# A change to a kernel

A Trainium2 kernel in raw Bass. Each change is traced through the code before it is run; then its result is given, and at the end why.

## The inputs

From the reference program:

~~~python
D_MODEL = 1024
BATCH = 1
SEQ = 1024
DEPTH = 1
CHUNK = 64
Q_BLOCK = 128
EPS = 1e-6
DA_HEADS = 4
DA_HEAD_DIM = 64
DA_V_DIM = 2 * DA_HEAD_DIM
DA_QK = DA_HEADS * 2 * DA_HEAD_DIM
DA_WIDTH = DA_HEADS * DA_V_DIM
GDN_HEADS = 4
GDN_K_DIM = 128
GDN_V_DIM = 128
GDN_QK = GDN_HEADS * GDN_K_DIM
GDN_WIDTH = GDN_HEADS * GDN_V_DIM
CONV_WIDTH = 4
N_BRANCHES = 2
D_IN = 2 * DA_QK + 2 * DA_WIDTH + 2 * GDN_QK + 2 * GDN_WIDTH + 2 * GDN_HEADS + N_BRANCHES * D_MODEL
kernel_name = "hybrid_diffattn_gdn_gated_merge"
_drawn_inputs = setup_inputs
def setup_inputs(seed: int = 0) -> dict:
    key = jax.random.key(seed)
    ks = jax.random.split(key, 16)
    f32 = jnp.float32
    x = jax.random.normal(ks[0], (BATCH, SEQ, D_MODEL), f32)
    norm_w = 1.0 + 0.02 * jax.random.normal(ks[1], (DEPTH, D_MODEL), f32)
    w_in = jax.random.normal(ks[2], (DEPTH, D_MODEL, D_IN), f32) * D_MODEL ** -0.5
    da_q_gain = 1.0 + 0.02 * jax.random.normal(ks[3], (DEPTH, DA_HEAD_DIM), f32)
    da_k_gain = 1.0 + 0.02 * jax.random.normal(ks[4], (DEPTH, DA_HEAD_DIM), f32)
    da_lambda = 0.1 * jax.random.normal(ks[5], (DEPTH, 4, DA_HEAD_DIM), f32)
    da_out_gain = 1.0 + 0.02 * jax.random.normal(ks[6], (DEPTH, DA_V_DIM), f32)
    gdn_conv_w = jax.random.normal(ks[7], (DEPTH, CONV_WIDTH, 2 * GDN_QK + GDN_WIDTH), f32) * CONV_WIDTH ** -0.5
    gdn_a_log = jnp.log(jax.random.uniform(ks[8], (DEPTH, GDN_HEADS), f32, 1.0, 16.0))
    dt = jnp.exp(jax.random.uniform(ks[9], (DEPTH, GDN_HEADS), f32, math.log(1e-3), math.log(1e-1)))
    gdn_dt_bias = dt + jnp.log(-jnp.expm1(-dt))
    gdn_norm_w = 1.0 + 0.02 * jax.random.normal(ks[10], (DEPTH, GDN_V_DIM), f32)
    w_up_da = jax.random.normal(ks[11], (DEPTH, DA_WIDTH, D_MODEL), f32) * DA_WIDTH ** -0.5
    w_up_gdn = jax.random.normal(ks[12], (DEPTH, GDN_WIDTH, D_MODEL), f32) * GDN_WIDTH ** -0.5
    w_out = jax.random.normal(ks[13], (DEPTH, D_MODEL, D_MODEL), f32) * D_MODEL ** -0.5
    return {"x": x, "norm_w": norm_w, "w_in": w_in, "da_q_gain": da_q_gain,
            "da_k_gain": da_k_gain, "da_lambda": da_lambda, "da_out_gain": da_out_gain,
            "gdn_conv_w": gdn_conv_w, "gdn_a_log": gdn_a_log, "gdn_dt_bias": gdn_dt_bias,
            "gdn_norm_w": gdn_norm_w, "w_up_da": w_up_da, "w_up_gdn": w_up_gdn, "w_out": w_out}
def setup_inputs(seed=0):
    import zlib
    import numpy as np
    out = dict(_drawn_inputs(seed))
    spreads = {}
    factors = {'norm_w': 3.653,
     'da_q_gain': 8.0,
     'da_k_gain': 8.0,
     'da_lambda': 3.821,
     'da_out_gain': 8.0,
     'gdn_norm_w': 8.0}
    for name, (base, spread) in spreads.items():
        noise = np.random.default_rng([zlib.crc32(name.encode()), seed]).standard_normal(out[name].shape)
        drawn = base * np.exp(spread * noise) if base else spread * noise
        out[name] = __import__('jax').numpy.asarray(drawn.astype(out[name].dtype))
    for name, factor in factors.items():
        out[name] = (out[name] * factor).astype(out[name].dtype)
    return out
~~~

## The kernel

This version passes the check below. Parts that the changes do not touch are left out, as marked.

~~~python
import math
from contextlib import ExitStack
import concourse.bass as bass
from concourse import mybir
F32 = mybir.dt.float32
F32R = mybir.dt.float32r
ALU = mybir.AluOpType
ACT = mybir.ActivationFunctionType
AX = mybir.AxisListType
P = 128
SEQ, DM = 1024, 1024
NT = SEQ // P
NK = DM // P
HALF = 512
CHUNK = 64
HEADS = 4
HD = 128
SUB = 64
# ... lines 19 to 28 left out
LEVELS = 3
NEG = -1.0e30
class Signal:
    def __init__(self, sem, per=1, lead=0):
        self.sem, self.per, self.lead = sem, per, lead
    def at(self, step, k=None):
        return step * self.per + (self.lead + (self.per if k is None else k))
def hybrid_block(nc, x, norm_w, w_in, da_q_gain, da_k_gain, da_lambda, da_out_gain, conv_w,
                 gdn_a_log, gdn_dt_bias, gdn_norm_w, w_up_da, w_up_gdn, w_out, out):
    ctx = ExitStack()
    with ctx:
        def sig(name, per=1, lead=0):
            return Signal(ctx.enter_context(nc.semaphore(name)), per, lead)
        def sb(scope, name, shape, dt=F32):
            return scope.enter_context(nc.sbuf_tensor(name, shape, dt))
# ... lines 44 to 54 left out
        ident = sb(ctx, "ident", [P, P])
        tri = sb(ctx, "tri", [P, P])
        all_ones = sb(ctx, "all_ones", [P, P])
        vec_rows = sb(ctx, "vec_rows", [64, P])
        vec = sb(ctx, "vec", [P, 64])
        half_conv = sb(ctx, "half_conv", [P, 12, TAPS])
        gain_b = sb(ctx, "gain_b", [P, 1])
        gain_a = sb(ctx, "gain_a", [P, 1])
        gain_qk = sb(ctx, "gain_qk", [P, 1])
        neg_lam = sb(ctx, "neg_lam", [P, 1])
        mask_lhs = sb(ctx, "mask_lhs", [P, P])
        neg_rows = sb(ctx, "neg_rows", [P, CHUNK])
        ones1 = sb(ctx, "ones1", [P, 1])
        token_scalars = sb(ctx, "token_scalars", [P, 8, NT, HEADS])
        a_dt = sb(ctx, "a_dt", [P, 2, HEADS])
        neg_half = sb(ctx, "neg_half", [P, 64])
        lam_rows = sb(ctx, "lam_rows", [P, 4, SUB])
        lam_junk = sb(ctx, "lam_junk", [P, SUB])
        lam_s = sb(ctx, "lam_s", [P, 4])
# ... lines 74 to 84 stand in the diff
        S = sb(scope_ab, "S", [P, HEADS, P])
        masks = sb(scope_ab, "masks", [P, 2, P])
        mask_neg = sb(scope_ab, "mask_neg", [P, P])
        unit = sb(scope_ab, "unit", [P, BLK])
        neg_unit = sb(scope_ab, "neg_unit", [P, 1])
        block_of = sb(scope_ab, "block_of", [P, N_BLK])
        even_odd = sb(scope_ab, "even_odd", [P, 2])
        scope = ExitStack()
        pre = sb(scope, "pre", [P, TAPS - 1 + SEQ])
        acc = sb(scope, "acc", [P, SEQ])
        th = sb(scope, "th", [P, SEQ])
        cw = sb(scope, "cw", [P, TAPS])
        ab_rows = sb(scope, "ab_rows", [8, SEQ])
        ab = sb(scope, "ab", [P, NT, 8])
        qk_st = sb(scope, "qk_st", [P, 2, 8, P])
# ... lines 100 to 105 left out
        scope = ExitStack()
# ... lines 107 to 110 left out
        at = sb(scope, "at", [P, 2, HEADS, P])
# ... lines 112 to 136 left out
        scope = ExitStack()
# ... lines 138 to 144 left out
        k_tok = sb(scope, "k_tok", [P, NT, 2, SUB])
# ... lines 146 to 159 left out
        scope = ExitStack()
# ... lines 161 to 165 left out
        scope = ExitStack()
        x_res = sb(scope, "x_res", [P, NT, DM])
        out_sb = sb(scope, "out_sb", [P, NT, DM])
        scope.close()
        m32 = zv[:, 0:8, :]
        vec_loaded = sig("vec_loaded")
        lam_loaded = sig("lam_loaded")
        ab_loaded = sig("ab_loaded")
        x_loaded = [sig(f"x_loaded{b}", 16) for b in range(NT)]
        consts_ready = sig("consts_ready")
        vec_T = sig("vec_T")
        vec_ready = sig("vec_ready")
        lam_sums = sig("lam_sums")
        lam_exp = sig("lam_exp")
        lam_ready = sig("lam_ready")
        row_sq_dve = sig("row_sq_dve")
# ... lines 182 to 188 stand in the diff
        w_loaded = [sig(f"w_loaded{b}", 16) for b in range(2)]
        w_hi_ready = sig("w_hi_ready")
        w_lo_ready = sig("w_lo_ready", lead=2)
        w_used = sig("w_used", lead=2)
        proj_half0 = sig("proj_half0")
        proj_out = sig("proj_out", 2, lead=2)
        conv_w_ready = sig("conv_w_ready")
        conv_acc = sig("conv_acc", TAPS, lead=TAPS)
        conv_th = sig("conv_th", lead=1)
        conv_done = sig("conv_done", lead=1)
        z_th_ready = sig("z_th_ready")
        z_silu = sig("z_silu", lead=1)
        ab_T = sig("ab_T")
        a2_dve = sig("a2_dve")
        a2_act = sig("a2_act")
# ... lines 204 to 289 left out
        m_hi_ready = sig("m_hi_ready")
        m_lo_ready = sig("m_lo_ready")
        x_res_loaded = sig("x_res_loaded", 16 * NT)
        out_mm = sig("out_mm", NT - 1)
        out_sum = sig("out_sum", NT, lead=NT)
        stored = sig("stored", 16)
        G_AB, G_ZB, G_FILL = 12, 13, 17
        G_QK = G_FILL + 2 * NT - 1
        G_C = G_QK + 2
        LAST_TILES = 3
        G_END = G_C + 4 * (HEADS - 1) + LAST_TILES
        PAIR_D = G_END
        PAIR_E = PAIR_D + NK
        passed = sig("passed")
        def settle(eng):
# ... lines 305 to 311 stand in the diff
        B_AT = {"state": 0, "products": 5, "v_new": 8, "update": 14, "X": 52, "Y4": 57, "X4": 62, "V4": 66, "out": 66,
                "Y5": 70, "X5": 75, "V5": 79, "Y6": 83, "V6": 87}
        def b_place(t, what):
            if t < 0:
                return 0 if what == "products" else B_AT[what] + B_FIRST - B_STEPS
            if t == NT - 1 and what == "out":
                return B_FIRST + t * B_STEPS + B_AT["X"]
            return B_FIRST + t * B_STEPS + B_AT[what]
        def b_events():
            events = []
            for g in range(B_TILES):
                events += [(48 * g + 24, "split", g, 0), (48 * g + 36, "take", g, 0),
                           (48 * g + 48, "take", g, 1), (48 * g + 48, "split", g, 1)]
            return events
        C_START, C_TILE = (24, 16, 8), (6, 5, 4, 3)
# ... lines 327 to 350 left out
        VEC_ROWS = [(0, conv_w[0].rearrange("w (c p) -> (w c) p", p=P)), (48, norm_w[0].rearrange("(k p) -> k p", p=P)),
                    (56, gdn_norm_w), (57, da_out_gain), (58, da_q_gain), (59, da_k_gain)]
# ... lines 353 to 361 left out
        def h_bank(n):
            return n if n < NK else (2 + n - NK if n < NK + 6 else n - NK - 4)
# ... lines 364 to 372 left out
        g_dram_rows = g_dram.ap().rearrange("t h n -> (t h) n")
        gate_b_flat = gate_b[:, :, :].rearrange("p n s -> p (n s)")
        block = ctx.enter_context(nc.Block())
        @block.sync
        def _(sp):
            def load_slab(pair, b, src):
                sp.wait_ge(w_lo_ready.sem, w_lo_ready.at(pair * 2 + (b - 2)))
                settle(sp)
                dst = w_raw[:, b, :]
                if len(src.shape) == 3:
                    dst = dst.rearrange("p (k n) -> p k n", k=src.shape[1])
                sp.dma_start(dst, src).then_inc(w_loaded[b].sem, 16)
            def load_tile(pair, col):
                for b in range(2):
                    load_slab(pair, b, w_in_k[:, 4 * b:4 * b + 4, bass.ds(col, P)])
# ... lines 388 to 398 stand in the diff
            sp.dma_start(a_dt[:, 1, :], gdn_dt_bias.broadcast_to([P, HEADS])).then_inc(ab_loaded.sem, 16)
            with sp.Fori(1, 12) as j:
                load_tile(j, j * P + COL_QB)
            load_tile(G_AB, COL_AB)
            with sp.Fori(0, HEADS) as j:
                load_tile(j + G_ZB, j * P + (COL_QB + 3 * WIDTH))
            def store_gate(t):
                sp.wait_ge(proj_out.sem, proj_out.at(t * 2 + (G_FILL + 1)))
                settle(sp)
                sp.dma_start(gate_dram_flat[bass.ds(t * P, P), :], gate_st[:, :]).then_inc(gate_stored.sem, 16)
            load_tile(G_FILL, COL_VA)
            load_tile(G_FILL + 1, COL_GATE)
            with sp.Fori(1, NT - 1) as t:
                load_tile(t * 2 + G_FILL, t * P + COL_VA)
                store_gate(t - 1)
# ... lines 414 to 418 left out
            with sp.Fori(1, HEADS) as h:
                load_tile(h * 4 + (G_C - 4), h * P + COL_QA)
                load_tile(h * 4 + (G_C - 3), h * P + COL_KA)
                for i in range(2):
                    load_tile(h * 4 + (G_C - 2 + i), h * P + (COL_GATE + DM + (HEADS * i - 1) * P))
            for i in range(2):
                load_tile(G_C + 4 * (HEADS - 1) + i, COL_GATE + DM + (HEADS * i + HEADS - 1) * P)
# ... lines 426 to 429 left out
            def load_gate(j, b):
                sp.wait_ge(gate_stored.sem, gate_stored.at(NT - 2))
                sp.wait_ge(c_y.sem, c_y.at(HEADS * NT - 1))
                sp.wait_ge(d_gated.sem, d_gated.at(j * 2 + (b - 2)))
                settle(sp)
                sp.dma_start(gate_a[:, b, :], gate_dram_flat[bass.ds((j * 2 + b) * P, P), :]).then_inc(gate_loaded[b].sem, 16)
            with sp.Fori(0, NK // 2 - 1) as j:
# ... lines 437 to 442 left out
            for c in range(2):
                for k in range(NK):
                    load_slab(PAIR_E + c * NK // 2 + k // 2, k % 2, w_out_k[:, k, c * HALF:(c + 1) * HALF])
                    for t in {7: [NT - 2, NT - 1]}.get(k, [k - 1] if k else []) if c == 0 else []:
                        sp.wait_ge(w_used.sem, w_used.at(PAIR_E * 2 - 1))
                        sp.wait_ge(d_gated.sem, d_gated.at(NK - 1))
                        sp.dma_start(x_res[:, t, :], x_t[:, t, :]).then_inc(x_res_loaded.sem, 16)
                    if c == 1:
                        sp.wait_ge(out_sum.sem, out_sum.at(0, k + 1))
                        sp.dma_start(out_t[:, k, 0:HALF], out_sb[:, k, 0:HALF]).then_inc(stored.sem, 16)
            for t in range(NT):
                sp.wait_ge(out_sum.sem, out_sum.at(1, t + 1))
                sp.dma_start(out_t[:, t, HALF:DM], out_sb[:, t, HALF:DM]).then_inc(stored.sem, 16)
            sp.wait_ge(stored.sem, stored.at(2 * NT - 1))
        @block.gpsimd
        def _(pool):
            made = [0]
            def link(ins):
                made[0] += 1
                ins.then_inc(consts_ready.sem, 1)
                pool.wait_ge(consts_ready.sem, made[0])
            pool.sem_inc(w_lo_ready.sem, w_lo_ready.lead)
            pool.sem_inc(qk_pow.sem, qk_pow.lead)
            link(pool.memset(ident[:, :], 0.0))
            link(pool.affine_select(out=ident[:, :], in_=ident[:, :], compare_op=ALU.not_equal, fill=1.0,
# ... lines 468 to 478 left out
            assert made[0] == N_CONSTS
# ... lines 480 to 483 left out
            def row_pow(t):
                pool.wait_ge(row_ms_ready.sem, row_ms_ready.at(t))
                pool.tensor_tensor(row_r[:, t:t + 1], row_ms[:, t:t + 1], neg_half[:, 0:1], ALU.pow)\
                    .then_inc(row_r_ready.sem, 1)
# ... lines 488 to 563 left out
                                       neg_half[:, 0:2 * NT], ALU.pow).then_inc(c_r.sem, 1)
                stream("start", 0)
                stream("start", 1)
                for t in range(NT):
                    stream("scores", t)
                    pool.wait_ge(c_oms.sem, c_oms.at(h * NT + t))
                    pool.tensor_tensor(at_s[:, 4:5], at_s[:, 3:4], neg_half[:, 0:1], ALU.pow).then_inc(c_opow.sem, 1)
                    stream("output", t)
            with pool.Fori(0, HEADS - 1) as h:
                head(h, False)
            head(HEADS - 1, True)
            with pool.Fori(0, NK) as p:
                for b in range(2):
                    split_lo(p + (PAIR_D + 1), b)
            with pool.Fori(0, NK - 1) as p:
                for b in range(2):
# ... lines 580 to 589 stand in the diff
            act.sem_inc(c_pT_sb.sem, c_pT_sb.lead)
            act.sem_inc(c_vtok.sem, c_vtok.lead)
            act.sem_inc(st_sq.sem, st_sq.lead)
            def split_hi(pair, b):
                act.wait_ge(w_loaded[b].sem, w_loaded[b].at(pair))
                act.wait_ge(w_used.sem, w_used.at(pair * 2 + (b - 2)))
# ... lines 596 to 632 stand in the diff
            act.activation(lam_s[:, 2:4], lam_s[:, 0:2], ACT.Exp).then_inc(lam_exp.sem, 1)
            def take_bank(dst, g, pair, half, func=ACT.Copy, scale=1.0):
                if half == 0:
                    act.wait_ge(proj_half0.sem, proj_half0.at(g))
                else:
                    act.wait_ge(w_used.sem, w_used.at(pair * 2 + 1))
                n = dst.shape[0]
                settle(act)
                act.activation(dst, PS[0:n, half, :], func, scale=scale).then_inc(proj_out.sem, 1)
            def conv_tile(g):
                split_hi(g + 1, 0)
                act.wait_ge(conv_acc.sem, conv_acc.at(g - 1))
                for half in range(2):
                    at = TAPS - 1 + half * HALF
                    take_bank(pre[:, at:at + HALF], g, g, half)
# ... lines 648 to 660 left out
            act.activation(log1p[:, 2, :, :], log1p[:, 1, :, :], ACT.Exp, scale=-1.0).then_inc(a2_act.sem, 1)
            act.activation(log1p[:, 7, :, :], ab[:, :, HEADS:2 * HEADS], ACT.Exp, scale=-1.0).then_inc(a2_act.sem, 1)
            def z_tile(j):
                split_hi(j + (G_ZB + 1), 0)
                for half in range(2):
# ... lines 666 to 668 left out
                    act.activation(sq8[:, half, :, :].rearrange("p c d -> p (c d)"), banks(2 + 2 * half), ACT.Square)\
# ... lines 670 to 676 left out
                act.activation(th[:, :], zv_flat[:, bass.ds(j * SEQ, SEQ)], ACT.Tanh, scale=0.5).then_inc(z_th_ready.sem, 1)
# ... lines 678 to 712 left out
            def decay_row(t):
# ... lines 714 to 720 left out
                act.activation(egl[:, t % 2, :], qd[:, :, P - 1], ACT.Copy).then_inc(eg_ready.sem, 1)
                if t + 1 < NT:
                    load_grow(t + 1)
            def take_X(t):
                act.wait_ge(x0_T.sem, x0_T.at(t))
                act.activation(X[:, :, :], bank4(2), ACT.Copy).then_inc(x0_ready.sem, 1)
            def take_Y(t, n):
                act.wait_ge(y_mm.sem, y_mm.at(t, n))
                rows = slice(CHUNK, P) if n == LEVELS else slice(0, P)
                act.activation(Y[rows, :], PS[rows, 3, 0:HEADS * CHUNK], ACT.Copy).then_inc(y_ready.sem, 1)
            def take_V(t, n):
                act.wait_ge(v_mm.sem, v_mm.at(t, n))
                level = 3 + n
                act.activation(halves(V[:, :, :], level, 1), halves(bank4(5), level, 1), ACT.Copy).then_inc(v_ready.sem, 1)
            def take_corner(t):
                act.wait_ge(v_mm.sem, v_mm.at(t, LEVELS))
                act.activation(V[0:CHUNK, :, CHUNK:P], PS[0:CHUNK, 4, 0:HEADS * CHUNK].rearrange("p (h n) -> p h n", h=HEADS),
                               ACT.Copy, scale=-1.0).then_inc(v_ready.sem, 1)
            def scaled_k(t):
# ... lines 740 to 742 left out
                for h in range(HEADS):
                    act.activation(k_tail[:, t % 2, h, :], bank4(2)[:, h, :], ACT.Copy, scale=token_scalars[:, 4, t, h:h + 1])\
                        .then_inc(kv_scaled.sem, 1)
            def scaled_v(t):
# ... lines 747 to 751 left out
                for h in range(HEADS):
                    act.activation(v_in[:, h, :], bank4(3)[:, h, :], ACT.Copy, scale=token_scalars[:, 2, t, h:h + 1])\
                        .then_inc(kv_scaled.sem, 1)
            def take_v_new(t):
# ... lines 756 to 758 left out
                act.activation(v_new[:, :, :], bank4(7), ACT.Copy).then_inc(vnew_ready.sem, 1)
            def out_squares(t):
                act.wait_ge(o_mm.sem, o_mm.at(t))
                for h in range(HEADS):
                    if h == 0 and t > 0:
                        act.wait_ge(on_T.sem, on_T.at(t - 1))
                    act.activation(on_b[:, h, :], bank4(6)[:, h, :], ACT.Square, accum_out=o_ss[:, h:h + 1])\
# ... lines 766 to 804 left out
            def head(h, last):
# ... lines 806 to 820 left out
                for s in (1, 0):
                    act.wait_ge(c_kT1.sem, c_kT1.at(h, 2 - s))
                    act.activation(qk_sq[:, s, :], banks(4 - 2 * s), ACT.Square).then_inc(c_sq.sem, 1)
                act.wait_ge(c_z.sem, h + 1)
                settle(act)
                act.activation(z_th[:, :], zv_flat[:, bass.ds(h * SEQ + 8 * SEQ, SEQ)], ACT.Tanh, scale=0.5)\
# ... lines 827 to 830 left out
                act.activation(v_tok[:, :, :].rearrange("p t d -> p (t d)"), banks(6), ACT.Copy).then_inc(c_vtok.sem, 1)
                act.wait_ge(c_kT2.sem, c_kT2.at(h))
                act.activation(k_hi[:, :], banks(2), ACT.Copy, scale=gain_qk[:, 0:1]).then_inc(c_kT.sem, 1)
                def exps(t):
# ... lines 835 to 838 left out
                    for m in range(2):
                        act.activation(prob[:, m, 0:n], banks(2 + 2 * m)[:, 0:n], ACT.Exp, bias=nm[:, m:m + 1],
                                       scale=r_qk[:, 0, t, m:m + 1], accum_out=l_sum[:, m:m + 1]).then_inc(c_p.sem, 1)
                exps(0)
                stream("start", 1)
                for t in range(NT):
# ... lines 845 to 848 left out
                    act.activation(probT[:, 0:t + 1, :].rearrange("p t d -> p (t d)"), banks(6)[:, 0:n], ACT.Copy)\
# ... lines 850 to 854 left out
                    act.activation(o_junk[:, :], PS[:, 6, 0:P], ACT.Square, accum_out=at_s[:, 0:1]).then_inc(c_oss.sem, 1)
# ... lines 856 to 861 left out
            for i, half, k in Y_ORDER:
                toks = slice(half * HALF, (half + 1) * HALF)
                act.activation(y_hi[:, 4 * i + k, toks], zv[:, (8, 0)[i] + k, toks], ACT.Copy).then_inc(yhi_ready.sem, 1)
            def round_m(n):
                act.wait_ge(d_gated.sem, d_gated.at(n))
                settle(act)
                act.activation(h_hi_flat[:, bass.ds(n * SEQ, SEQ)], zv_flat[:, bass.ds(n * SEQ, SEQ)], ACT.Copy, scale=0.5)\
                    .then_inc(m_hi_ready.sem, 1)
            split_hi(PAIR_D + 1, 0)
            split_hi(PAIR_D + 1, 1)
            with act.Fori(1, NK) as n:
                split_hi(n + (PAIR_D + 1), 0)
                round_m(n - 1)
                split_hi(n + (PAIR_D + 1), 1)
            act.wait_ge(d_gated.sem, d_gated.at(NK - 1))
            act.activation(h_hi[:, NK - 1, :], m32[:, NK - 1, :], ACT.Copy, scale=0.5).then_inc(m_hi_ready.sem, 1)
            with act.Fori(0, NK - 1) as p:
                for b in range(2):
                    split_hi(p + (PAIR_E + 1), b)
        @block.tensor
        def _(pe):
            pe.sem_inc(w_used.sem, w_used.lead)
            for s_ in (c_kT1, c_pT, c_o, st_T):
                pe.sem_inc(s_.sem, s_.lead)
# ... lines 886 to 909 stand in the diff
                yield None
                pe.matmul(dst, w, lo, start=False, stop=False)
                yield None
                mm = pe.matmul(dst, lo_w, hi, start=False, stop=last)
                yield mm
            def projection(g, pair, first=False):
                order = [(0, 0), (1, 0), (0, 1), (1, 1)] if first else [(0, 0), (0, 1), (1, 0), (1, 1)]
                for kh, half in order:
                    pe.wait_ge(w_lo_ready.sem, w_lo_ready.at(pair * 2 + kh))
                    if kh == 0:
                        pe.wait_ge(proj_out.sem, proj_out.at(g - 1, half + 1))
                    for k in range(4):
                        if first:
                            pe.wait_ge(h_lo_ready.sem, h_lo_ready.at(half * NK + 4 * kh + k))
                        cols = slice(k * P, (k + 1) * P)
                        toks = slice(half * HALF, (half + 1) * HALF)
                        steps = three_passes(PS[:, half, :], w_hi[:, kh, cols], w_lo[:, kh, cols],
                                             h_hi[:, 4 * kh + k, toks], h_lo[:, 4 * kh + k, toks],
                                             kh == 0 and k == 0, kh == 1 and k == 3)
                        for mm in steps:
                            if mm is not None and k == 3:
                                if half == 1:
                                    mm.then_inc(w_used.sem, 1)
                                elif kh == 1:
                                    mm.then_inc(proj_half0.sem, 1)
                            yield
            def whole(steps):
                for _ in steps:
                    pass
            def take(steps, n):
# ... lines 940 to 954 stand in the diff
                fill = projection(j + G_ZB, j + G_ZB)
                take(fill, 12)
                if between is not None:
                    between()
                take(fill, 14)
                for b in range(2):
                    pe.wait_ge(st_ready.sem, st_ready.at(j * 2 + b))
                    pe.wait_ge(st_sq.sem, st_sq.at(j * 2 + (b - 2)))
                    for c in range(8):
                        last = pe.transpose(PS[:, 2 + 2 * b + c // 4, (c % 4) * P:(c % 4 + 1) * P], qk_st[:, b, c, :], ident[:, :])
                    last.then_inc(st_T.sem, 1)
                    take(fill, 6 if b == 0 else 48)
            def ab_transposes():
                pe.wait_ge(proj_out.sem, proj_out.at(G_AB))
                for t in range(NT):
                    last = pe.transpose(PS[:, 6, t * 8:(t + 1) * 8], ab_rows[:, t * P:(t + 1) * P], ident[0:8, 0:8])
# ... lines 971 to 997 left out
            def products(t):
# ... lines 999 to 1004 left out
                each_head(lambda h: pe.transpose(bank4(2)[:, h, :], k(h), ident[:, :]), kv_T)
                each_head(lambda h: pe.transpose(bank4(3)[:, h, :], v(h), ident[:, :]), kv_T)
# ... lines 1007 to 1029 left out
            def out_transpose(t):
# ... lines 1031 to 1033 left out
                each_head(lambda h: pe.transpose(bank4(7)[:, h, :], on_b[:, h, :], ident[:, :]), on_T)
            def first_X(t):
                pe.wait_ge(v0_ready.sem, v0_ready.at(t))
                pe.wait_ge(kv_scaled.sem, kv_scaled.at(t, HEADS))
                each_head(lambda h: pe.transpose(bank4(2)[:, h, :], V[:, h, :], ident[:, :]), x0_T)
# ... lines 1039 to 1055 left out
            def level_V(t, n):
                pe.wait_ge(x_ready.sem, x_ready.at(t, n))
                each_head(lambda h: pe.transpose(bank4(5)[:, h, :], X[:, h, :], ident[:, :]), v_mm)
# ... lines 1059 to 1104 left out
            def qk_transposes(h):
                pe.wait_ge(c_p.sem, c_p.at(h * NT - 1))
                pe.wait_ge(proj_out.sem, proj_out.at(h * 4 + (G_C - 3)))
                for s in (1, 0):
                    for t in range(NT):
                        mm = pe.transpose(PS[:, 4 - 2 * s + t // 4, (t % 4) * P:(t % 4 + 1) * P],
                                          qk_raw[:, s, t * P:(t + 1) * P], ident[:, :])
                    mm.then_inc(c_kT1.sem, 1)
            def out_transpose(st):
                pe.wait_ge(c_on.sem, c_on.at(st))
                pe.transpose(PS[:, 7, 0:P], on_a[:, :], ident[:, :]).then_inc(c_oT.sem, 1)
            def head(h, last):
# ... lines 1117 to 1120 left out
                for t in range(NT):
                    mm = pe.transpose(PS[:, 6 + t // 4, (t % 4) * P:(t % 4 + 1) * P], v_st[:, t * P:(t + 1) * P], ident[:, :])
                mm.then_inc(c_vT.sem, 1)
                take(fill, start[1])
                pe.wait_ge(c_ktok.sem, c_ktok.at(h))
                for t in range(NT):
                    mm = pe.transpose(PS[:, 2 + t // 4, (t % 4) * P:(t % 4 + 1) * P],
                                      k_tok[:, t, :, :].rearrange("p s d -> p (s d)"), ident[:, :])
                mm.then_inc(c_kT2.sem, 1)
# ... lines 1130 to 1133 left out
                def scores(t):
                    n = (t + 1) * P
                    q_cols = slice(t * P, (t + 1) * P)
                    rows = [slice(m * SUB, (m + 1) * SUB) for m in range(2)]
                    pe.wait_ge(c_p.sem, c_p.at(h * NT + t - 1, 2))
                    for at in range(0, n, HALF):
                        to = min(at + HALF, n)
                        for q, k, first in ((q_hi, k_hi, True), (q_hi, k_lo, False), (q_lo, k_hi, False)):
                            for m in range(2):
                                pe.matmul(PS[:, 2 + 2 * m + at // HALF, 0:to - at], q[rows[m], q_cols], k[rows[m], at:to],
                                          start=first, stop=False, skip_group_check=True)
                    end = (n - 1) % HALF + 1
                    for m in range(2):
                        pe.matmul(PS[:, 2 + 2 * m + (n - 1) // HALF, end - CHUNK:end], mask_lhs[rows[m], :],
                                  neg_rows[rows[m], :], start=False, stop=True, skip_group_check=True)\
                            .then_inc(c_s.sem, 1)
                scores(0)
                for t in range(NT):
# ... lines 1152 to 1163 left out
                    for k in range(t + 1):
                        mm = pe.transpose(PS[:, 6 + k // 4, (k % 4) * P:(k % 4 + 1) * P], prob_c[:, k * P:(k + 1) * P], ident[:, :])
                    mm.then_inc(c_pT.sem, 1)
                    take(fill, tile[2])
                    pe.wait_ge(c_pT_sb.sem, c_pT_sb.at(st))
                    for k in range(t + 1):
                        mm = pe.matmul(PS[:, 6, 0:P], probT[:, k, :], v_tok[:, k, :], start=(k == 0), stop=(k == t))
                    mm.then_inc(c_o.sem, 1)
# ... lines 1172 to 1185 left out
            with pe.Fori(0, NK) as n:
                for i in range(2):
                    pe.wait_ge(w_lo_ready.sem, w_lo_ready.at(n * 2 + (PAIR_D * 2 + i)))
                    for half in range(2):
                        pe.wait_ge(d_gated.sem, d_gated.at(n - 1, 1 + half + 2 * i))
                        for k in range(4):
                            pe.wait_ge(ylo_ready.sem, ylo_ready.at(Y_ORDER.index((i, half, k))))
                            cols, toks = slice(k * P, (k + 1) * P), slice(half * HALF, (half + 1) * HALF)
                            for mm in three_passes(PS[:, 2 + 2 * i + half, :], w_hi[:, i, cols], w_lo[:, i, cols],
                                                   y_hi[:, 4 * i + k, toks], y_lo[:, 4 * i + k, toks], k == 0, k == 3):
                                if mm is not None and k == 3:
                                    mm.then_inc((d_up if half == 0 else w_used).sem, 1)
            pe.wait_ge(proj_out.sem, proj_out.at(G_END - 1))
            with pe.Fori(0, 2) as c:
                for k in range(NK):
# ... lines 1201 to 1204 left out
                    for t in order:
# ... lines 1206 to 1212 left out
                        mm = pe.matmul(PS[:, t, :], h_lo[:, k, toks], w_hi[:, b, :], start=False, stop=(k == NK - 1))
                        if t == order[-1]:
                            mm.then_inc(w_used.sem, 1)
                        elif k == NK - 1:
                            mm.then_inc(out_mm.sem, 1)
        @block.vector
        def _(dve):
            for s_ in (conv_acc, conv_done, z_silu, c_z, c_ms, st_sum, c_pc, c_on, c_y, d_gated, out_sum):
                dve.sem_inc(s_.sem, s_.lead)
            def channel_parameters():
                dve.wait_ge(vec_T.sem, 1)
                dve.tensor_copy(vec[:, 0:60], PS[:, 7, 0:60]).then_inc(vec_ready.sem, 1)
                dve.wait_ge(vec_ready.sem, 1)
                dve.tensor_scalar(half_conv[:, :, :].rearrange("p c w -> p w c"),
                                  vec[:, 0:48].rearrange("p (w c) -> p w c", c=12), 0.5, None, ALU.mult).then_inc(vec_ready.sem, 1)
                dve.tensor_scalar(gain_b[:, :], vec[:, 56:57], 0.5, None, ALU.mult).then_inc(vec_ready.sem, 1)
                dve.tensor_scalar(gain_a[:, :], vec[:, 57:58], 0.5 * (1.0 - LAMBDA_INIT), None, ALU.mult).then_inc(vec_ready.sem, 1)
                dve.scalar_tensor_tensor(out=gain_qk[:, :], in0=vec[:, 58:59], scalar=SUB ** -0.5, in1=vec[:, 59:60],
                                         op0=ALU.mult, op1=ALU.mult).then_inc(vec_ready.sem, 1)
            def square_rows(t):
# ... lines 1233 to 1244 stand in the diff
                dve.wait_ge(h_hi_ready.sem, h_hi_ready.at(n))
                dve.scalar_tensor_tensor(out=h_lo[:, k, toks], in0=PS[:, h_bank(n), :], scalar=vec[:, 48 + k:49 + k],
                                         in1=h_hi[:, k, toks].bitcast(F32), op0=ALU.mult, op1=ALU.subtract)\
# ... lines 1248 to 1268 stand in the diff
                    dve.wait_ge(lam_sums.sem, 1)
                dve.tensor_tensor_reduce(lam_junk[:, :], lam_rows[:, 2 * i, :], lam_rows[:, 2 * i + 1, :], 1.0, 0.0,
                                         ALU.mult, ALU.add, lam_s[:, i:i + 1]).then_inc(lam_sums.sem, 1)
            dve.wait_ge(lam_exp.sem, 1)
            dve.tensor_tensor(neg_lam[:, :], lam_s[:, 3:4], lam_s[:, 2:3], ALU.subtract).then_inc(lam_ready.sem, 1)
            dve.wait_ge(lam_ready.sem, 1)
            dve.tensor_scalar(neg_lam[:, :], neg_lam[:, :], -LAMBDA_INIT, None, ALU.add).then_inc(lam_ready.sem, 1)
            dve.wait_ge(consts_ready.sem, N_CONSTS)
            dve.reduce_sum(unit[:, :], ident[:, :].rearrange("p (b i) -> p i b", i=BLK), AX.X).then_inc(units_ready.sem, 1)
            dve.reduce_sum(block_of[:, :], ident[:, :].rearrange("p (b i) -> p b i", i=BLK), AX.X).then_inc(units_ready.sem, 1)
            dve.tensor_scalar(mask_neg[:, :], tri[:, :], -1.0, -NEG, ALU.add, ALU.mult).then_inc(units_ready.sem, 1)
            dve.wait_ge(units_ready.sem, 3)
            dve.tensor_scalar(neg_unit[:, :], unit[:, 0:1], -1.0, None, ALU.mult).then_inc(units_ready.sem, 1)
            dve.reduce_sum(even_odd[:, :], block_of[:, :].rearrange("p (q e) -> p e q", e=2), AX.X).then_inc(units_ready.sem, 1)
            dve.wait_ge(h_lo_ready.sem, h_lo_ready.at(2 * NK - 1))
            dve.memset(pre[:, 0:TAPS - 1], 0.0).then_inc(pre_zero.sem, 1)
            dve.wait_ge(pre_zero.sem, 1)
            dve.wait_ge(vec_ready.sem, 5)
            with dve.Fori(0, 12) as c:
# ... lines 1288 to 1292 left out
                for tap in range(TAPS):
                    src = pre[:, tap:tap + SEQ]
                    if tap == 0:
                        ins = dve.tensor_scalar(acc[:, :], src, cw[:, 0:1], None, ALU.mult)
                    else:
                        dve.wait_ge(conv_acc.sem, conv_acc.at(c, tap))
                        ins = dve.scalar_tensor_tensor(out=acc[:, :], in0=src, scalar=cw[:, tap:tap + 1], in1=acc[:, :],
                                                       op0=ALU.mult, op1=ALU.add)
                    ins.then_inc(conv_acc.sem, 1)
                dve.wait_ge(conv_th.sem, conv_th.at(c))
                dve.scalar_tensor_tensor(out=conv_flat[:, bass.ds(c * SEQ, SEQ)], in0=th[:, :], scalar=1.0, in1=acc[:, :],
                                         op0=ALU.add, op1=ALU.mult).then_inc(conv_done.sem, 1)
# ... lines 1305 to 1309 left out
            def z_tile(j):
                for b in range(2):
# ... lines 1312 to 1316 left out
                    dve.tensor_scalar(qk_ms[:, b, :], qk_ms[:, b, :], EPS, None, ALU.add).then_inc(st_sum.sem, 1)
                dve.wait_ge(z_th_ready.sem, z_th_ready.at(j))
                z = zv_flat[:, bass.ds(j * SEQ, SEQ)]
                dve.scalar_tensor_tensor(out=z, in0=th[:, :], scalar=1.0, in1=z, op0=ALU.add, op1=ALU.mult)\
# ... lines 1321 to 1335 left out
            link(dve.tensor_tensor(L[0], ab[:, :, 0:HEADS], bc(a_dt[:, 1, :]), ALU.add))
# ... lines 1337 to 1340 left out
            link(dve.tensor_scalar(L[3], L[2], 2.0, None, ALU.add))
# ... lines 1342 to 1344 left out
            link(dve.tensor_scalar(L[5], L[4], 2.0 / 15, 2.0 / 13, ALU.mult, ALU.add))
            for n in (11, 9, 7, 5, 3, 1):
                link(dve.tensor_tensor(L[5], L[5], L[4], ALU.mult))
                link(dve.tensor_scalar(L[5], L[5], 2.0 / n, None, ALU.add))
            link(dve.tensor_tensor(L[5], L[5], L[3], ALU.mult))
            link(dve.scalar_tensor_tensor(out=L[5], in0=L[0], scalar=0.0, in1=L[5], op0=ALU.max, op1=ALU.add))
            link(dve.scalar_tensor_tensor(out=T[6], in0=L[5], scalar=-1.0, in1=bc(a_dt[:, 0, :]), op0=ALU.mult, op1=ALU.mult))
            assert done[0] == A2_G, done[0]
            link(dve.tensor_scalar(L[6], L[7], 1.0, None, ALU.add))
# ... lines 1354 to 1386 left out
            def rest(t):
                dve.wait_ge(kv_scaled.sem, kv_scaled.at(t))
                dve.wait_ge(ks_mm.sem, ks_mm.at(t))
                for h in range(HEADS):
                    dve.scalar_tensor_tensor(out=r_in[:, h, :], in0=bank4(7)[:, h, :], scalar=scalar(3, t, h), in1=v_in[:, h, :],
                                             op0=ALU.mult, op1=ALU.add).then_inc(r_ready.sem, 1)
# ... lines 1393 to 1395 left out
            def triangles(t):
# ... lines 1397 to 1408 left out
                dve.scalar_tensor_tensor(out=u_diag[:, :, :], in0=u_quad[:, :, BLK:2 * BLK], scalar=even_odd[:, 1:2],
                                         in1=u_diag[:, :, :], op0=ALU.mult, op1=ALU.add).then_inc(u_diag_ready.sem, 1)
# ... lines 1411 to 1417 left out
            def first_column(t):
# ... lines 1419 to 1422 left out
                dve.scalar_tensor_tensor(out=v_diag[:, :, 1:BLK], in0=u_rows[0][:, :, :], scalar=neg_unit[:, 0:1],
                                         in1=unit[:, 1:BLK].unsqueeze(1).broadcast_to([P, HEADS, BLK - 1]),
                                         op0=ALU.mult, op1=ALU.add).then_inc(v_diag_ready.sem, 1)
# ... lines 1426 to 1441 left out
            def carried(t):
                dve.wait_ge(s_mm.sem, s_mm.at(t))
                if t > 0:
                    dve.wait_ge(sg_ready.sem, sg_ready.at(t))
                    dve.tensor_tensor(S[:, :, :], Sg[:, :, :], bank4(7), ALU.add).then_inc(s_ready.sem, 1)
                else:
                    dve.tensor_copy(S[:, :, :], bank4(7)).then_inc(s_ready.sem, 1)
            def out_mean(t):
# ... lines 1450 to 1455 left out
                dve.tensor_scalar(o_ms[:, :], o_ms[:, :], 1.0 / HD, EPS, ALU.mult, ALU.add).then_inc(o_ms_ready.sem, 1)
# ... lines 1457 to 1501 left out
            def head(h):
# ... lines 1503 to 1507 left out
                for s in (1, 0):
                    dve.wait_ge(c_sq.sem, c_sq.at(h, 2 - s))
                    ms = r_ms[:, s, :, :].rearrange("p t s -> p (t s)")
                    dve.reduce_sum(ms, qk_sq[:, s, :].rearrange("p (n d) -> p n d", d=SUB), AX.X).then_inc(c_ms.sem, 1)
                    dve.wait_ge(c_ms.sem, c_ms.at(h, 3 - 2 * s))
                    dve.tensor_scalar(ms, ms, 1.0 / SUB, EPS, ALU.mult, ALU.add).then_inc(c_ms.sem, 1)
                dve.wait_ge(c_r.sem, c_r.at(h, 1))
                dve.wait_ge(c_kT1.sem, c_kT1.at(h))
                dve.tensor_tensor(k_tok[:, :, :, :], banks(2).rearrange("p (t s d) -> p t s d", s=2, d=SUB),
                                  r_qk[:, 1, :, :].unsqueeze(3).broadcast_to([P, NT, 2, SUB]), ALU.mult)\
# ... lines 1518 to 1520 left out
                dve.scalar_tensor_tensor(out=z, in0=z_th[:, :], scalar=1.0, in1=z, op0=ALU.add, op1=ALU.mult)\
# ... lines 1522 to 1536 left out
                def combine(t):
# ... lines 1538 to 1549 left out
                    dve.scalar_tensor_tensor(out=prob_c[:, 0:n], in0=prob[:, 1, 0:n], scalar=at_s[:, 8:9],
                                             in1=prob[:, 0, 0:n], op0=ALU.mult, op1=ALU.add).then_inc(c_pc.sem, 1)
                maxima(0)
                combine(0)
                for t in range(NT):
# ... lines 1555 to 1561 left out
                    dve.tensor_scalar(at_s[:, 3:4], at_s[:, 2:3], EPS, None, ALU.add).then_inc(c_oms.sem, 1)
# ... lines 1563 to 1588 left out
            def merge(n, gates_b):
# ... lines 1590 to 1592 left out
                for i, g in enumerate((g_a, g_b)):
                    if i == 0 and n < NK - 1:
                        dve.wait_ge(gate_loaded[n % 2].sem, gate_loaded[n % 2].at(n // 2))
                    for half in range(2):
# ... lines 1597 to 1600 left out
                        dve.scalar_tensor_tensor(out=g[half], in0=g[half], scalar=1.0, in1=PS[:, 2 + 2 * i + half, :],
                                                 op0=ALU.add, op1=ALU.mult).then_inc(d_gated.sem, 1)
                    if i == 0 and n > 0:
                        m_rest(n - 1)
                for half in range(2):
                    dve.wait_ge(d_gated.sem, d_gated.at(n, 3 + half))
                    dve.tensor_tensor(zv_flat[:, bass.ds(n * SEQ + half * HALF, HALF)], g_a[half], g_b[half], ALU.add)\
# ... lines 1608 to 1612 left out
            for c in range(2):
                for t in range(NT):
# ... lines 1615 to 1619 left out
                    dve.tensor_tensor(out_sb[:, t, cols], PS[:, t, :], x_res[:, t, cols], ALU.add).then_inc(out_sum.sem, 1)
_INS = ["x", "norm_w", "w_in", "da_q_gain", "da_k_gain", "da_lambda", "da_out_gain", "gdn_conv_w",
        "gdn_a_log", "gdn_dt_bias", "gdn_norm_w", "w_up_da", "w_up_gdn", "w_out"]
def kernel(**inputs):
# ... lines 1624 to 1628 left out
    for name in _INS:
        a = _np.ascontiguousarray(inputs[name])
        arrays[f"in_{name}"] = a
        args.append(nc.dram_tensor(f"in_{name}", a.shape, F32, kind="ExternalInput").ap())
    args.append(nc.dram_tensor("out_0", (1, SEQ, DM), F32, kind="ExternalOutput").ap())
# ... lines 1634 to 1636 left out
~~~

## The check

Each version is built for the chip and then run in the instruction-level simulator with its race detector on. The run must end, and the outputs must be finite and agree with the reference within bounds. A version can fail by a data race, a semaphore race, a deadlock, NaN or inf, wrong values, a read of memory that it has not written, or a refusal by the build. The simulator fills memory that was never written with NaN and refuses most reads of bytes that still belong to an earlier tile.

## Change 1, to the kernel above

~~~diff
--- before.py
+++ after.py
@@ -74,11 +74,11 @@
         PS = ctx.enter_context(nc.psum_tensor("PS", [P, 8, HALF], F32))
         scope = ExitStack()
         x_in = sb(scope, "x_in", [P, NT, DM])
-        diag_r = sb(scope, "diag_r", [P, NT, P])
         row_sq = sb(scope, "row_sq", [P, NT])
         row_ms = sb(scope, "row_ms", [P, NT])
         row_r = sb(scope, "row_r", [P, NT])
         sq_junk = sb(scope, "sq_junk", [P, 2, DM])
+        act_junk = sb(scope, "act_junk", [P, 1])
         scope.close()
         scope_ab = ExitStack()
         conv_out = sb(scope_ab, "conv_out", [P, 12, SEQ])
@@ -182,7 +182,9 @@
         row_sq_act = sig("row_sq_act")
         row_ms_ready = sig("row_ms_ready")
         row_r_ready = sig("row_r_ready")
-        diag_ready = sig("diag_ready")
+        x_scaled = sig("x_scaled")
+        table_ready = sig("table_ready")
+        norm_loaded = sig("norm_loaded")
         xT_ready = sig("xT_ready")
         h_hi_ready = sig("h_hi_ready")
         h_lo_ready = sig("h_lo_ready")
@@ -305,7 +307,7 @@
             eng.sem_inc(passed.sem, 1)
         A2_ABS, A2_G, A2_DECAY, A2_ALL = 4, 24, 28, 34
         N_CONSTS, N_UNITS = 11, 5
-        WARM = 10
+        WARM = 14
         Y_ORDER = [(i, half, k) for i in range(2) for half in range(2) for k in range(4)]
         B_TILES = 2 * NT + 1
         B_FIRST, B_STEPS = 122, 90
@@ -388,11 +390,17 @@
             sp.sem_inc(gate_stored.sem, gate_stored.lead)
             def load_x(t):
                 sp.dma_start(x_in[:, t, :], x_rows[t * P:(t + 1) * P, :]).then_inc(x_loaded[t].sem, 16)
+            def load_vec(row, col, src):
+                sp.dma_start(vec_rows[row:row + src.shape[0], col:col + src.shape[1]], src).then_inc(vec_loaded.sem, 16)
             for t in range(NT // 2):
                 load_x(t)
             load_tile(0, COL_QB)
             for t in range(NT // 2, NT):
                 load_x(t)
+            for row, rows in VEC_ROWS:
+                load_vec(row, 0, rows)
+            for row, rows in ((58, da_q_gain), (59, da_k_gain)):
+                load_vec(row, SUB, rows)
             sp.dma_start(lam_rows[:, :, :].rearrange("p a b -> p (a b)"),
                           da_lambda.rearrange("o a b -> o (a b)").broadcast_to([P, 4 * SUB])).then_inc(lam_loaded.sem, 16)
             sp.dma_start(a_dt[:, 0, :], gdn_a_log.broadcast_to([P, HEADS])).then_inc(ab_loaded.sem, 16)
@@ -580,10 +588,9 @@
                     split_lo(p + (PAIR_E + 1), b)
         @block.scalar
         def _(act):
-            for row, src in VEC_ROWS:
-                act.dma_start(vec_rows[row:row + src.shape[0], 0:src.shape[1]], src).then_inc(vec_loaded.sem, 16)
-            for row, src in ((58, da_q_gain), (59, da_k_gain)):
-                act.dma_start(vec_rows[row:row + 1, SUB:P], src).then_inc(vec_loaded.sem, 16)
+            act.dma_start(vec[:, 48:56], norm_w[0].rearrange("(k p) -> p k", p=P)).then_inc(norm_loaded.sem, 16)
+            act.wait_ge(consts_ready.sem, 1)
+            act.activation(act_junk[:, :], ident[:, 0:1], ACT.Square).then_inc(table_ready.sem, 1)
             act.sem_inc(proj_out.sem, proj_out.lead)
             act.sem_inc(conv_th.sem, conv_th.lead)
             act.sem_inc(c_p.sem, c_p.lead)
@@ -596,37 +603,26 @@
                 act.activation(w_hi[:, b, :], w_raw[:, b, :], ACT.Copy).then_inc(w_hi_ready.sem, 1)
             def square_rows(t):
                 act.wait_ge(x_loaded[t].sem, x_loaded[t].at(0))
-                act.activation(sq_junk[:, 1, :], x_in[:, t, :], ACT.Square, accum_out=row_sq[:, t:t + 1])\
+                act.activation(sq_junk[:, t % 2, :], x_in[:, t, :], ACT.Square, accum_out=row_sq[:, t:t + 1])\
                     .then_inc(row_sq_act.sem, 1)
-                act.wait_ge(row_sq_act.sem, row_sq_act.at(t // 2))
-            def diagonal(t):
-                act.wait_ge(row_r_ready.sem, row_r_ready.at(t))
-                act.activation(diag_r[:, t, :], ident[:, :], ACT.Copy, scale=row_r[:, t:t + 1]).then_inc(diag_ready.sem, 1)
             def round_h(n):
                 half, k = n // NK, n % NK
                 act.wait_ge(xT_ready.sem, xT_ready.at(n))
                 if n == 0:
-                    act.wait_ge(vec_ready.sem, 1)
+                    act.wait_ge(norm_loaded.sem, 16)
                 act.activation(h_hi[:, k, half * HALF:(half + 1) * HALF], PS[:, h_bank(n), :], ACT.Copy,
                                scale=vec[:, 48 + k:49 + k]).then_inc(h_hi_ready.sem, 1)
-            square_rows(1)
-            diagonal(0)
-            diagonal(1)
-            square_rows(3)
-            diagonal(2)
-            diagonal(3)
+            for t in range(1, NT // 2):
+                if t == 3:
+                    act.wait_ge(row_sq_act.sem, row_sq_act.at(0))
+                square_rows(t)
             for b in range(2):
                 split_hi(0, b)
-            square_rows(5)
-            for n in range(NK):
-                round_h(n)
-                if n == 1:
-                    square_rows(7)
-                    diagonal(4)
-                    diagonal(5)
-                if n == 2:
-                    diagonal(6)
-                    diagonal(7)
+            for t in range(NT // 2, NT):
+                act.wait_ge(row_sq_act.sem, row_sq_act.at(t - 3))
+                square_rows(t)
+                round_h(2 * (t - NT // 2))
+                round_h(2 * (t - NT // 2) + 1)
             for n in range(NK, 2 * NK):
                 round_h(n)
             act.wait_ge(lam_sums.sem, 2)
@@ -886,24 +882,21 @@
             pe.wait_ge(consts_ready.sem, 2)
             for n in range(WARM):
                 pe.matmul(PS[:, n % 2, 0:P], ident[:, :], ident[:, :], start=True, stop=True)
-            def scaled_transpose(t, n):
+            def transpose_x(t, n):
                 half, k = n // NK, n % NK
-                return pe.matmul(PS[:, h_bank(n), (t % 4) * P:(t % 4 + 1) * P], x_in[:, t, k * P:(k + 1) * P],
-                                 diag_r[:, t, :], start=True, stop=True)
+                return pe.transpose(PS[:, h_bank(n), (t % 4) * P:(t % 4 + 1) * P], x_in[:, t, k * P:(k + 1) * P], ident[:, :])
             def first_half():
                 for t in range(NT // 2):
-                    pe.wait_ge(diag_ready.sem, diag_ready.at(t))
-                    if t == 0:
-                        pe.wait_ge(vec_ready.sem, 1)
+                    pe.wait_ge(x_scaled.sem, x_scaled.at(t))
                     for k in range(NK):
-                        mm = scaled_transpose(t, k)
+                        mm = transpose_x(t, k)
                         if t == NT // 2 - 1:
                             mm.then_inc(xT_ready.sem, 1)
             def second_half(k):
-                pe.wait_ge(diag_ready.sem, diag_ready.at(NT - 1))
+                pe.wait_ge(x_scaled.sem, x_scaled.at(NT - 1))
                 pe.wait_ge(h_lo_ready.sem, h_lo_ready.at(k + 2))
                 for t in range(NT // 2, NT):
-                    mm = scaled_transpose(t, NK + k)
+                    mm = transpose_x(t, NK + k)
                 mm.then_inc(xT_ready.sem, 1)
             def three_passes(dst, w, lo_w, hi, lo, first, last):
                 pe.matmul(dst, w, hi, start=first, stop=False)
@@ -940,15 +933,16 @@
                 for _ in range(n):
                     next(steps, None)
             first_tile = projection(0, 0, first=True)
-            pe.wait_ge(vec_loaded.sem, 16 * (len(VEC_ROWS) + 2))
-            pe.transpose(PS[:, 7, 0:60], vec_rows[0:60, :], ident[0:60, 0:60]).then_inc(vec_T.sem, 1)
-            pe.wait_ge(consts_ready.sem, N_CONSTS)
             first_half()
             take(first_tile, 6)
             for k in range(NK):
                 take(first_tile, 3)
                 second_half(k)
             whole(first_tile)
+            pe.wait_ge(consts_ready.sem, N_CONSTS)
+            pe.wait_ge(vec_loaded.sem, 16 * (len(VEC_ROWS) + 2))
+            pe.wait_ge(h_lo_ready.sem, h_lo_ready.at(2 * NK - 1))
+            pe.transpose(PS[:, 7, 0:60], vec_rows[0:60, :], ident[0:60, 0:60]).then_inc(vec_T.sem, 1)
             with pe.Fori(1, G_ZB) as g:
                 whole(projection(g, g))
             def z_tile(j, between=None):
@@ -1233,12 +1227,15 @@
                 dve.wait_ge(x_loaded[t].sem, x_loaded[t].at(0))
                 dve.tensor_tensor_reduce(sq_junk[:, 0, :], x_in[:, t, :], x_in[:, t, :], 1.0, 0.0, ALU.mult, ALU.add,
                                          row_sq[:, t:t + 1]).then_inc(row_sq_dve.sem, 1)
-                dve.wait_ge(row_sq_dve.sem, row_sq_dve.at(t // 2))
+                dve.wait_ge(row_sq_dve.sem, row_sq_dve.at(0))
             def mean_square(t):
-                if t % 2:
-                    dve.wait_ge(row_sq_act.sem, row_sq_act.at(t // 2))
+                if t > 0:
+                    dve.wait_ge(row_sq_act.sem, row_sq_act.at(t - 1))
                 dve.tensor_scalar(row_ms[:, t:t + 1], row_sq[:, t:t + 1], 1.0 / DM, EPS, ALU.mult, ALU.add)\
                     .then_inc(row_ms_ready.sem, 1)
+            def scale_rows(t):
+                dve.wait_ge(row_r_ready.sem, row_r_ready.at(t))
+                dve.tensor_scalar(x_in[:, t, :], x_in[:, t, :], row_r[:, t:t + 1], None, ALU.mult).then_inc(x_scaled.sem, 1)
             def rest_of_h(n):
                 half, k = n // NK, n % NK
                 toks = slice(half * HALF, (half + 1) * HALF)
@@ -1248,21 +1245,18 @@
                     .then_inc(h_lo_ready.sem, 1)
             square_rows(0)
             mean_square(0)
+            for t in range(NT // 2):
+                scale_rows(t)
+                mean_square(t + 1)
+            for n in range(NK):
+                rest_of_h(n)
+                if n % 2 == 0:
+                    scale_rows(NT // 2 + n // 2)
+                    if n < 6:
+                        mean_square(NT // 2 + 1 + n // 2)
+            for n in range(NK, 2 * NK):
+                rest_of_h(n)
             channel_parameters()
-            mean_square(1)
-            square_rows(2)
-            mean_square(2)
-            mean_square(3)
-            square_rows(4)
-            mean_square(4)
-            mean_square(5)
-            rest_of_h(0)
-            rest_of_h(1)
-            square_rows(6)
-            mean_square(6)
-            mean_square(7)
-            for n in range(2, 2 * NK):
-                rest_of_h(n)
             dve.wait_ge(lam_loaded.sem, 16)
             for i in range(2):
                 if i:
~~~

### Trace

1. The diff, in order.
- Allocation: `diag_r` goes; `act_junk` [P,1] arrives in the scope of `x_in`.
- Semaphores: `diag_ready` goes; `x_scaled`, `table_ready`, `norm_loaded` arrive.
- `WARM` goes from 10 to 14 (banks 0 and 1).
- Sync queue: `load_vec` now fills `vec_rows`.
- Scalar start: a DMA fills `vec[:, 48:56]`; after `consts_ready` 1, a Square reads `ident[:, 0:1]`.
- Scalar: squares for tiles 1 to 7, into `sq_junk[:, t % 2, :]`; the diagonals are gone; `round_h(0)` waits on `norm_loaded`.
- Tensor: a plain transpose of scaled `x_in`; the `vec_rows` transpose moves after the first tile.
- Vector: one square (tile 0), `scale_rows` in place, `channel_parameters` last.

2. Space. `diag_r` held 8 x 128 x 4 = 4096 bytes per partition and `act_junk` adds a few, so the scope shrinks.

3. Are the `vec_rows` writes whole? `load_vec(row, 0, rows)` writes rows 0 to 59; rows 58 and 59 get columns 0:64, then `load_vec(row, SUB, rows)` gives columns 64:128. That makes 6 + 2 DMAs, and the tensor queue waits for 16 * (6 + 2) = 128, the full count. Closed by that wait.

4. Who writes `vec[:, 48:56]` before it is read? The DMA with `norm_loaded` does. `round_h(0)` waits for 16. `rest_of_h(n)` waits on `h_hi_ready.at(n)`, which follows that wait. Later `channel_parameters` rewrites `vec[:, 0:60]` after `vec_T`, whose transpose follows `h_lo_ready.at(15)` = 16, so every earlier reader on both engines has finished. The layout `(k p) -> p k` puts norm_w[k*128+p] in column 48+k, the same values that the transpose gives. The last dim has stride 128, which the Trainium skill's DMA page describes as one descriptor per element: slow, but it lowers.

5. Bank 7 for the moved transpose: h_bank gives bank 7 to n = 7 and n = 13. Both are consumed before `h_lo_ready` reaches 16. Closed. `h_bank(14)` = 2 is written in `second_half(6)` after `h_lo_ready.at(8)` = 9, so n = 8 (bank 2) has been read.

6. Do the counts of the row statistics agree? Tile 0 is squared on the vector queue with wait `row_sq_dve.at(0)` = 1. Tile t > 0 is the t-th scalar increment, and `mean_square(t)` waits `row_sq_act.at(t - 1)` = t: tile 1 waits 1, tile 4 waits 4, tile 7 waits 7. `scale_rows(t)` waits `row_r_ready.at(t)`, which lies downstream of that square, so the in-place write of `x_in[:, t, :]` comes after the scalar read. The transposes wait on `x_scaled`: first half t+1, second half 8. Ordered.

7. Can the chain lock? Vector: scale 0 to 3 interleaved with mean 1 to 4. Mean 4 needs scalar square 4, which stands before `round_h(0)`. `scale_rows(4)` follows `rest_of_h(0)`; mean 5 needs square 5, issued after `round_h(1)`, which needs only the first transposes. At the end `scale_rows(7)` follows `rest_of_h(6)`, needing `round_h(6)`, issued after square 7. `second_half(0)` needs `x_scaled` 8 and `h_lo_ready` 3. No cycle appears in the printed lines; the gpsimd placement of `row_pow` among its splits is left out.

8. Is `ident` stable when the new scalar Square reads it? The gpsimd queue runs `link(pool.memset(ident...))`: this raises `consts_ready` to 1 and gpsimd waits for 1. Next comes `link(pool.affine_select(out=ident[:, :], in_=ident[:, :], ... fill=1.0`, raising it to 2. The scalar queue has `act.wait_ge(consts_ready.sem, 1)` and then reads `ident[:, 0:1]`. The same value 1 releases both the scalar read and the gpsimd rewrite. The affine_select covers all of `ident`, column 0 included, and waits for nothing from the scalar engine: `table_ready` has no printed waiter. The tensor queue, by contrast, waits for `consts_ready` 2. So the read and the write of `ident[:, 0:1]` are unordered. The result is junk and either value is finite, yet the overlap is a read-write race.

9. Are the two `sq_junk` slots still private to one engine? Before, vector used slot 0 and scalar used slot 1. Now the scalar loop for t = 1, 2, 3 writes slots 1, 0, 1. Vector `square_rows(0)` writes `sq_junk[:, 0, :]` after `x_loaded[0]`. Scalar t = 2 writes `sq_junk[:, 0, :]` after `x_loaded[2]` only; the sole extra wait is at t == 3, on `row_sq_act`. Nothing on the scalar queue before t = 2 depends on `row_sq_dve`. A second unordered pair, write against write. DMA completion order does not help: the Trainium skill's DMA page says completion is not FIFO per issuing engine, and the load of tile 2 does not imply that the vector op ended in any case.

10. Scalar against itself: t = 3 reuses slot 1 after `row_sq_act` 1 (tile 1 done); t = 4 reuses slot 0 after 2 (tile 2 done); t = 7 reuses slot 1 after 5 (tile 5 done). These close.

11. Operand legality: the vector `tensor_scalar` on `x_in` with a [P,1] scalar is in SBUF, and the transpose is fp32 into fp32 PSUM, 128 columns inside one bank. Fine.

12. Weighing. The arithmetic, counts and PSUM banks hold. Two pairs lack an order: the scalar Square of `ident[:, 0:1]` against the gpsimd affine_select, released by the same increment and so met within the first instructions; and the vector and scalar writes to `sq_junk[:, 0, :]`. Neither corrupts the output, since both results are scratch, but the race detector judges the accesses. The forecast is a data race, on `ident` first.

Verdict before the run: it fails with a data race (chance of passing: 4 in 100).

### Result

The version was refused by the build.

~~~text
ValueError: Your last dimension for in_norm_w ap.ap=[[1, 128], [128, 8]] isn't contiguous! This results in O(n) DMAs for 1 element each. Fix or silence with `dma_start(..., allow_slow_non_contiguous=True)` or `with nc.allow_non_contiguous_dma(reason=...)`, which add [1, 1] padding
  line 1628, in kernel: hybrid_block(nc, *args)
  line 589, in hybrid_block: @block.scalar
  line 591, in _: act.dma_start(vec[:, 48:56], norm_w[0].rearrange("(k p) -> p k", p=P)).then_inc(norm_loaded.sem, 16)
~~~

## Trying a fix

The build refuses the new scalar DMA into `vec[:, 48:56]`. Its source `"(k p) -> p k"` has the pattern [[1, 128], [128, 8]]: the last dimension steps 128 elements, so each of the 1024 values is a separate run. Step 4 saw that stride but took it as accepted. A repair can load norm_w contiguously, yet keep it ahead of the late `vec_rows` transpose. Eight contiguous rows, an early tensor transpose into bank 7 and a scalar copy do this; the first half must then wait for the copy, since n = 7 writes bank 7. No other printed DMA uses that pattern. Steps 8 and 9 name two races which the refusal hid: the Square needs `consts_ready` 2, and scalar tile 2 needs `row_sq_dve` 1 before writing slot 0.

~~~diff
--- before.py
+++ after.py
@@ -80,4 +80,5 @@
         sq_junk = sb(scope, "sq_junk", [P, 2, DM])
         act_junk = sb(scope, "act_junk", [P, 1])
+        norm_rows = sb(scope, "norm_rows", [NK, P])
         scope.close()
         scope_ab = ExitStack()
@@ -186,4 +187,6 @@
         table_ready = sig("table_ready")
         norm_loaded = sig("norm_loaded")
+        norm_T = sig("norm_T")
+        norm_ready = sig("norm_ready")
         xT_ready = sig("xT_ready")
         h_hi_ready = sig("h_hi_ready")
@@ -589,7 +592,8 @@
         @block.scalar
         def _(act):
-            act.dma_start(vec[:, 48:56], norm_w[0].rearrange("(k p) -> p k", p=P)).then_inc(norm_loaded.sem, 16)
-            act.wait_ge(consts_ready.sem, 1)
+            act.dma_start(norm_rows[:, :], norm_w[0].rearrange("(k p) -> k p", p=P)).then_inc(norm_loaded.sem, 16)
+            act.wait_ge(consts_ready.sem, 2)
             act.activation(act_junk[:, :], ident[:, 0:1], ACT.Square).then_inc(table_ready.sem, 1)
+            act.wait_ge(table_ready.sem, 1)
             act.sem_inc(proj_out.sem, proj_out.lead)
             act.sem_inc(conv_th.sem, conv_th.lead)
@@ -610,11 +614,15 @@
                 act.wait_ge(xT_ready.sem, xT_ready.at(n))
                 if n == 0:
-                    act.wait_ge(norm_loaded.sem, 16)
+                    act.wait_ge(norm_ready.sem, 1)
                 act.activation(h_hi[:, k, half * HALF:(half + 1) * HALF], PS[:, h_bank(n), :], ACT.Copy,
                                scale=vec[:, 48 + k:49 + k]).then_inc(h_hi_ready.sem, 1)
             for t in range(1, NT // 2):
+                if t == 2:
+                    act.wait_ge(row_sq_dve.sem, row_sq_dve.at(0))
                 if t == 3:
                     act.wait_ge(row_sq_act.sem, row_sq_act.at(0))
                 square_rows(t)
+            act.wait_ge(norm_T.sem, 1)
+            act.activation(vec[:, 48:56], PS[:, 7, 0:NK], ACT.Copy).then_inc(norm_ready.sem, 1)
             for b in range(2):
                 split_hi(0, b)
@@ -883,4 +891,6 @@
             for n in range(WARM):
                 pe.matmul(PS[:, n % 2, 0:P], ident[:, :], ident[:, :], start=True, stop=True)
+            pe.wait_ge(norm_loaded.sem, 16)
+            pe.transpose(PS[:, 7, 0:NK], norm_rows[:, :], ident[0:NK, 0:NK]).then_inc(norm_T.sem, 1)
             def transpose_x(t, n):
                 half, k = n // NK, n % NK
@@ -934,4 +944,5 @@
                     next(steps, None)
             first_tile = projection(0, 0, first=True)
+            pe.wait_ge(norm_ready.sem, 1)
             first_half()
             take(first_tile, 6)
~~~

The DMA now reads contiguous rows, and load, transpose, copy and first reader are each joined by a wait. The copy precedes every other use of bank 7. `norm_rows` adds 512 bytes per partition where `diag_r` gave back 4096, and two semaphores arrive. The races of steps 8 and 9 close, and no new wait points backwards. What remains is risk in left-out lines, above all the gpsimd order and readers that relied on the earlier `channel_parameters`. Chance of passing: 77 in 100.

The patched version passed the check.

The patched version passes: the check accepts the contiguous load with its early transpose and copy. It was not run on a chip. The patch cures the refusal but gives up the direct DMA into `vec`. The wait before `first_half()` is wider than needed: only k = 7 writes bank 7, yet every first-half transpose now waits for the copy, which stands behind scalar squares 1 to 3. A third `sq_junk` slot, 4096 bytes more per partition, would remove the need for the `row_sq_dve` wait if the space and the later tensors on those bytes allow it. No run tested alone the hunks for steps 8 and 9, so neither race is proven.

## Why change 1 failed

The message supplies the rule that decides the case: in a raw Bass kernel like this one, `dma_start` refuses a source whose last dimension is not contiguous unless the call or an enclosing context permits it. The Trainium skill's DMA page gives the cost, one descriptor per element, and advises rearranging so that the last dimension is contiguous. Before the change the same weights came in through `VEC_ROWS`, as rows with a last step of 1, and a tensor transpose turned them, which kept these lines clear of the check.

On a chip. The build refuses this version, so no program exists and nothing reaches a chip.

The trace in hindsight. Step 4 went wrong. It looked at this very line, noted that "The last dim has stride 128", and closed with "slow, but it lowers". It took a statement of what such a pattern costs for a sign that the builder accepts it without a flag. A correct forecast needed the builder's own check to be considered. Step 11 checked operand legality and left this new DMA out.

Steps 8 and 9 found gaps in the order of the printed lines, and the patched version has neither: its scalar queue waits for `consts_ready` 2, and for `row_sq_dve` before tile 2. No run showed either as a race. A build refusal comes before any race, so step 12's forecast of a data race named the wrong kind of failure.

To carry over. When a change adds a DMA or rearranges one, as here where it replaces a contiguous load plus an on-chip transpose, write out the [step, count] pairs and check that the last step is 1, or that the call or an enclosing context gives the builder's permission for a non-contiguous last dimension.
